# A change to a kernel

A Trainium2 kernel in Tile for eight cores. Each change is traced through the code before it is run; then its result is given, and at the end why.

## The inputs

From the reference program:

~~~python
D_MODEL = 2048
BATCH = 1
SEQ = 1024
DEPTH = 2
CHUNK = 64
Q_BLOCK = 128
N_A_LAYERS = DEPTH // 2
N_B_LAYERS = DEPTH - N_A_LAYERS
MLA_HEADS = 16
MLA_NOPE = 128
MLA_ROPE = 64
MLA_V = 128
Q_RANK = 512
KV_RANK = 512
MLA_WIDTH = MLA_HEADS * MLA_V
MLA_IN = Q_RANK + KV_RANK + MLA_ROPE + MLA_WIDTH
ROPE_THETA = 10000.0
SW_HEADS = 32
SW_KV_HEADS = 4
SW_HEAD_DIM = 64
SW_WIDTH = SW_HEADS * SW_HEAD_DIM
WINDOW = 128
WIN_CHUNKS = WINDOW // CHUNK
ALIBI_MAX_EXP = 8.0
EPS = 1e-6
NEG = -1e30
kernel_name = "yoco_mla_swa_sink_hybrid"
_drawn_inputs = setup_float32
def setup_float32(seed: int = 0) -> dict:
    key = jax.random.key(0)
    ks = jax.random.split(key, 24)
    f32 = jnp.float32
    def w(k, shape, fan_in):
        return jax.random.normal(k, shape, f32) * (fan_in ** -0.5)
    def gain(k, shape):
        return 1.0 + 0.02 * jax.random.normal(k, shape, f32)
    nA, nB = N_A_LAYERS, N_B_LAYERS
    return {
        "x": jax.random.normal(ks[0], (BATCH, SEQ, D_MODEL), f32),
        "a_norm_g": gain(ks[1], (nA, D_MODEL)),
        "a_w_in": w(ks[2], (nA, D_MODEL, MLA_IN), D_MODEL),
        "a_q_norm_g": gain(ks[3], (nA, Q_RANK)),
        "a_w_uq": w(ks[4], (nA, Q_RANK, MLA_HEADS * (MLA_NOPE + MLA_ROPE)), Q_RANK),
        "a_kv_norm_g": gain(ks[5], (nA, KV_RANK)),
        "a_w_ukv": w(ks[6], (nA, KV_RANK, MLA_HEADS * (MLA_NOPE + MLA_V)), KV_RANK),
        "a_qn_g": gain(ks[7], (nA, MLA_NOPE)),
        "a_qr_g": gain(ks[8], (nA, MLA_ROPE)),
        "a_kn_g": gain(ks[9], (nA, MLA_NOPE)),
        "a_kr_g": gain(ks[10], (nA, MLA_ROPE)),
        "a_w_o": w(ks[11], (nA, MLA_WIDTH, D_MODEL), MLA_WIDTH),
        "kv_norm_g": gain(ks[12], (D_MODEL,)),
        "w_kv": w(ks[13], (D_MODEL, 2 * SW_KV_HEADS * SW_HEAD_DIM), D_MODEL),
        "k_norm_g": gain(ks[14], (SW_HEAD_DIM,)),
        "b_norm_g": gain(ks[15], (nB, D_MODEL)),
        "b_w_in": w(ks[16], (nB, D_MODEL, 2 * SW_WIDTH), D_MODEL),
        "b_q_norm_g": gain(ks[17], (nB, SW_HEAD_DIM)),
        "b_sinks": 0.5 * jax.random.normal(ks[18], (nB, SW_HEADS), f32),
        "b_w_o": w(ks[19], (nB, SW_WIDTH, D_MODEL), SW_WIDTH),
    }
def setup_float32(seed=0):
    import zlib
    import numpy as np
    out = dict(_drawn_inputs(seed))
    spreads = {}
    factors = {'a_norm_g': 8.0,
     'a_q_norm_g': 8.0,
     'a_kv_norm_g': 8.0,
     'a_qn_g': 8.0,
     'a_qr_g': 8.0,
     'a_kn_g': 8.0,
     'a_kr_g': 8.0,
     'kv_norm_g': 8.0,
     'k_norm_g': 8.0,
     'b_norm_g': 8.0,
     'b_q_norm_g': 8.0,
     'b_sinks': 5.718}
    for name, (base, spread) in spreads.items():
        noise = np.random.default_rng([zlib.crc32(name.encode()), seed]).standard_normal(out[name].shape)
        drawn = base * np.exp(spread * noise) if base else spread * noise
        out[name] = __import__('jax').numpy.asarray(drawn.astype(out[name].dtype))
    for name, factor in factors.items():
        out[name] = (out[name] * factor).astype(out[name].dtype)
    return out
def setup_inputs():
    return {k: jnp.asarray(v).astype(jnp.bfloat16) for k, v in setup_float32(0).items()}
~~~

## The kernel

This version passes the check below. Parts that the changes do not touch are left out, as marked.

~~~python
import numpy as np
import concourse.bass as bass
import concourse.tile as tile
from concourse import mybir
ALL8 = ("core_a", "core_b", "hbm")
GROUPS = [list(range(8))]
F32 = mybir.dt.float32
F16 = mybir.dt.float16
BF16 = mybir.dt.bfloat16
AF = mybir.ActivationFunctionType
ALU = mybir.AluOpType
AX = mybir.AxisListType
# ... lines 13 to 20 left out
def _tables():
# ... lines 22 to 38 left out
    nsl = np.broadcast_to(-slopes.reshape(8, 1, 4), (8, 128, 4)).copy()
# ... lines 40 to 44 left out
def kernel(tc, ins, outs):
# ... lines 46 to 65 left out
    from contextlib import ExitStack
    from concourse.replica_groups import get_cc_xor_peer_info
    incs = [sum(bin(get_cc_xor_peer_info(c * 8 + r, r).peer_dma_mask).count("1") for r in range(1, 8)) for c in range(16)]
    st = ExitStack()
    with st:
        wpool = st.enter_context(tc.sbuf_pool(name="wp", bufs=10))
        cp = st.enter_context(tc.sbuf_pool(name="cp", bufs=1))
        sa = st.enter_context(ExitStack())
        A = sa.enter_context(tc.sbuf_pool(name="A", bufs=1))
        ps_mm = st.enter_context(tc.psum_pool(name="ps_mm", bufs=2))
        ps_tr = st.enter_context(tc.psum_pool(name="ps_tr", bufs=2))
        PEONLY = {mybir.EngineType.PE}
        PAD = {mybir.EngineType.PE, mybir.EngineType.Activation, mybir.EngineType.DVE, mybir.EngineType.Pool}
        def hold(load, after):
            if after is not None:
# ... lines 81 to 83 left out
        def wload(srcs, after=None, hfs=(0, 1)):
# ... lines 85 to 99 left out
        def wat(tiles, dt=BF16):
            return lambda kt: (tiles[kt // 8][:] if dt is BF16 else tiles[kt // 8][:].bitcast(dt))[:, kt % 8, :]
# ... lines 102 to 163 left out
        def silu_gm(pool, psum, n, fs=None):
            gm = pool.tile([128, n], F32, name="gm")
            if fs is None:
                nc.vector.tensor_scalar_max(out=gm[:], in0=psum, scalar1=-40.0)
            else:
                nc.vector.tensor_scalar(out=gm[:], in0=psum, scalar1=fs, scalar2=-40.0, op0=ALU.mult, op1=ALU.max)
            return gm
        def silu_act(pool, gm, n, dst, eng=None):
            e = pool.tile([128, n], F32, name="ge", bufs=1)
            nc.scalar.activation(out=e[:], in_=gm[:], func=AF.Exp, scale=-1.0)
            nc.scalar.activation(out=e[:], in_=e[:], func=AF.Ln, bias=one[:], scale=1.0)
            nc.scalar.activation(out=e[:], in_=e[:], func=AF.Exp, scale=-1.0)
            (eng or nc.gpsimd).tensor_tensor(out=dst, in0=gm[:], in1=e[:], op=ALU.mult)
# ... lines 177 to 182 left out
        cc = st.enter_context(
            tc.collective(replica_groups=GROUPS, shared_outs=[kv_all[:], q_all[:], o_rcv[:]], sems=15)
        )
        with tc.sbuf_pool(name="A2", bufs=2) as A2, tc.psum_pool(name="psS", bufs=2) as psS:
# ... lines 187 to 197 left out
            def cnorm(p, g, name):
# ... lines 199 to 206 left out
                for b in range(2):
                    sl = slice(b * 256, b * 256 + 256)
                    nc.scalar.copy(out=hl[:, 0, sl], in_=cg[:, sl])
# ... lines 210 to 213 left out
            def ctrans(hl, dst, v):
# ... lines 215 to 217 left out
                if v == 0:
                    nc.scalar.copy(out=dst[:, 0:512], in_=pt[:])
# ... lines 220 to 238 left out
                pt = ps_tr.tile([128, 4, 128], BF16, name="pt", tag="tr")
# ... lines 240 to 251 left out
            with tc.manual_schedule(engines=PAD):
                wz = A.tile([128, 512], BF16, name="wz")
                nc.vector.memset(wz[:], 0.0)
                pz = ps_mm.tile([128, 512], F32, name="pmm", tag="mm")
# ... lines 256 to 260 left out
                pkv = ps_mm.tile([128, 512], F32, name="pmm", tag="mm")
                pkr = ps_mm.tile([128, 512], F32, name="pmm", tag="mm")
# ... lines 263 to 273 left out
                nc.vector.tensor_reduce(out=ssx[:], in_=ssx4[:], axis=AX.X, op=ALU.add)
                nc.vector.tensor_scalar(out=epsr[:], in0=ssx[:], scalar1=EPS / 2048, scalar2=EPS * EPS, op0=ALU.mult, op1=ALU.add)
# ... lines 276 to 280 left out
                hl = cnorm(pkv, g_ckv, "kv")
                pcq = ps_mm.tile([128, 512], F32, name="pmm", tag="mm")
                latent_mm(pcq, w_cq, 512, 0, 3)
                ptk = ps_tr.tile([128, 128], F16, name="ptk", tag="tr")
                nc.tensor.transpose(out=ptk[:], in_=krh[:], identity=id16[:])
                nc.scalar.copy(out=kv_my[:, 1024:1152], in_=ptk[:])
                latent_mm(pcq, w_cq, 512, 3, 4)
                ctrans(hl, kv_my, 0)
                latent_mm(pcq, w_cq, 512, 4, 5)
                ctrans(hl, kv_my, 1)
                xr = A.tile([128, 2048], F16, name="xr", tag="osnd")
                nc.vector.tensor_scalar_mul(out=xr[:], in0=xb[:], scalar1=rx[:])
                latent_mm(pcq, w_cq, 512, 5, 16)
                hlq = cnorm(pcq, g_cq, "q")
                h16 = A.tile([128, 16, 128], F16, name="h16", tag="hh")
                px = psS.tile([128, 16, 128], F16, name="px", tag="S0", bufs=1)
                for kt in range(16):
                    nc.tensor.transpose(out=px[:, kt, :], in_=xr[:, kt * 128 : kt * 128 + 128], identity=id16[:])
            gates, sgb, pgs = {}, {}, {}
            def gate_load(b, after):
                t = wpool.tile([128, 16, 256], BF16, name="w", tag="w")
                for q in range(2):
                    ld = nc.sync.dma_start(
                        out=t[:, q * 8 : q * 8 + 8, :],
                        in_=w_in[q * 1024 : q * 1024 + 1024, 1088 + b * 256 : 1344 + b * 256].rearrange("(k p) n -> p k n", p=128),
                    )
                    hold(ld, after)
                gates[b] = t
            inc = cc.remote_dma_broadcast_einops(kv_all[:], kv_my[:], remote_sem=cc.sems[0], repeat="R p f -> S p R f")
            cc.wait_inc(cc.sems[0], inc, acquire=[kv_all[:]])
            kv_trig = cc.last_trigger
            hold(nc.sync.dma_start(out=w_uq_t[:], in_=w_uq.rearrange("(k p) n -> p k n", p=128)), kv_trig)
            def gate(b, k0=0, k1=16):
                if k0 == 0:
                    pgs[b] = ps_mm.tile([128, 512], F32, name="pmm", tag="mm")
# ... lines 316 to 324 stand in the diff
                for j in range(2):
                    nc.tensor.transpose(out=pt[:, j, :], in_=sgb[b][:, j * 128 : j * 128 + 128], identity=id16[:])
                nc.scalar.copy(out=sgT[:, b * 2 : b * 2 + 2, :], in_=pt[:])
            KT = A.tile([128, 4, 1024], F16, name="KT")
            V = A.tile([128, 8, 256], F16, name="V", tag="lv")
            o_snd = A.tile([128, 8, 256], F16, name="o_snd", tag="osnd")
            R, QTs, Ss, Os, PTs = {}, {}, {}, {}, {}
            PK, PQ, KS = {}, {}, {}
            def projK(t):
                pk = ps_mm.tile([128, 512], F32, name="pmm", tag="mm")
                for v in range(2):
                    for k in range(4):
                        nc.tensor.matmul(
                            pk[:, 0:256],
                            kv_all[:, t, (v * 4 + k) * 128 : (v * 4 + k + 1) * 128],
                            w_ukv_t[:, k, :].rearrange("p (h c) -> p h c", h=2)[:, :, 0:128],
                            start=(v + k == 0), stop=(v == 1 and k == 3),
                        )
                for k in range(4):
                    nc.tensor.matmul(
                        pk[:, 256:512],
                        kv_all[:, t, k * 128 : (k + 1) * 128],
                        w_ukv_t[:, k, :].rearrange("p (h c) -> p h c", h=2)[:, :, 128:256],
                        start=(k == 0), stop=(k == 3),
                    )
                PK[t] = pk
            def projQ(t):
                pq = ps_mm.tile([128, 512], F32, name="pmm", tag="mm")
                for v in range(2):
                    for k in range(4):
                        nc.tensor.matmul(
                            pq[:, 0:384],
                            q_all[:, t, (v * 4 + k) * 128 : (v * 4 + k + 1) * 128],
                            w_uq_t[:, k, :],
                            start=(v + k == 0), stop=(v == 1 and k == 3),
                        )
                PQ[t] = pq
            def normK_act(t):
                pk = PK[t]
                sk = A2.tile([128, 2], F32, name="sk")
                for h in range(2):
                    nc.scalar.activation(out=junk[:, 0:128], in_=pk[:, h * 128 : h * 128 + 128], func=AF.Square, accum_out=sk[:, h : h + 1])
                rk = rsqrt(A2, sk[:], 2, 1.0 / 128, "rk")
                ks = A2.tile([128, 4, 128], F16, name="ks", bufs=3)
# ... lines 369 to 371 left out
            def normK_dve(t):
                pk = PK.pop(t)
# ... lines 374 to 382 left out
            def normQ(t, rope=None):
                rope = rope or nc.gpsimd
                pq = PQ.pop(t)
                sq = A2.tile([128, 4], F32, name="sqs")
# ... lines 387 to 391 left out
                rq = rsqrt(A2, sq[:], 4, 1.0 / 128, "rq")
                qs = A2.tile([128, 2, 128], F16, name="qs")
                qr = A2.tile([128, 2, 64], F32, name="qr")
                for h in range(2):
                    nc.vector.scalar_tensor_tensor(
                        out=qr[:, h, :], in0=pq[:, h * 192 + 128 : h * 192 + 192], scalar=rq[:, 2 + h : 3 + h], in1=gqr[:], op0=ALU.mult, op1=ALU.mult
                    )
                for h in range(2):
                    nc.vector.scalar_tensor_tensor(
                        out=qs[:, h, :], in0=pq[:, h * 192 : h * 192 + 128], scalar=rq[:, h : 1 + h], in1=gqk[:], op0=ALU.mult, op1=ALU.mult
                    )
                qa = A2.tile([128, 2, 64], F32, name="qa")
                qb = A2.tile([128, 2, 64], F32, name="qb")
                cb = lambda lo, hi: cs_t[:, t, lo:hi].unsqueeze(1).to_broadcast([128, 2, hi - lo])
                rope.tensor_tensor(out=qb[:, :, 0:32], in0=qr[:, :, 32:64], in1=cb(64, 96), op=ALU.mult)
                rope.tensor_tensor(out=qb[:, :, 32:64], in0=qr[:, :, 0:32], in1=cb(96, 128), op=ALU.mult)
                rope.tensor_tensor(out=qa[:], in0=qr[:], in1=cb(0, 64), op=ALU.mult)
                qrd = A2.tile([128, 2, 2, 64], F16, name="qrd")
                for d in range(2):
                    rope.tensor_tensor(out=qrd[:, :, d, :], in0=qa[:], in1=qb[:], op=ALU.add)
                R[t] = (qs, qrd)
            def transK(t):
                ks, _ = KS.pop(t)
                pt = ps_tr.tile([128, 512], F16, name="ptk4", tag="tr")
                for j in range(4):
                    nc.tensor.transpose(out=pt[:, j * 128 : j * 128 + 128], in_=ks[:, j, :], identity=id16[:])
                nc.vector.tensor_copy(out=KT[:, :, t * 128 : t * 128 + 128], in_=pt[:].rearrange("p (a b) -> p a b", a=4))
            def transQ(t):
                qs, qrd = R.pop(t)
                pt = ps_tr.tile([128, 512], F16, name="ptq4", tag="tr")
                for h in range(2):
                    nc.tensor.transpose(out=pt[:, h * 128 : h * 128 + 128], in_=qs[:, h, :], identity=id16[:])
                for h in range(2):
                    nc.tensor.transpose(out=pt[:, 256 + h * 128 : 384 + h * 128], in_=qrd[:, h, :, :].rearrange("p a b -> p (a b)"), identity=id16[:])
                QT = A2.tile([128, 4, 128], F16, name="QT")
                nc.scalar.copy(out=QT[:].rearrange("p a b -> p (a b)"), in_=pt[:])
                QTs[t] = QT
# ... lines 429 to 441 stand in the diff
            units = [(t, h) for t in range(6) for h in range(2)] + [(6, 0), (7, 0), (6, 1), (7, 1)]
            slot = {u: i % 2 for i, u in enumerate(units)}
            def scores(t, h):
                QT = QTs[t]
                nk = (t + 1) * 128
                S = psS.tile([128, 1024], F32, name="S", tag="S%d" % slot[t, h], bufs=1)
                for k0 in range(0, nk, 512):
                    k1 = min(nk, k0 + 512)
                    last = k1 == nk
                    nc.tensor.matmul(S[:, k0:k1], QT[:, h, :], KT[:, h, k0:k1], start=True, stop=False)
                    nc.tensor.matmul(S[:, k0:k1], QT[:, h, :], KT[:, 2 + h, k0:k1], start=False, stop=False)
                    nc.tensor.matmul(S[:, k0:k1], QT[:, 2 + h, :], kv_all[:, k0 // 128 : k1 // 128, 1024:1152], start=False, stop=not last)
                    if last:
                        nc.tensor.matmul(S[:, nk - 128 : nk], m1, m2, start=False, stop=True)
                nm = A2.tile([128, 1], F32, name="nm%d" % slot[t, h])
                nc.vector.tensor_reduce(out=nm[:], in_=S[:, 0:nk], axis=AX.X, op=ALU.max, negate=True)
                Ss[t, h] = (S, nm)
            def smax(t, h):
                S, nm = Ss[t, h]
                nk = (t + 1) * 128
                P = A2.tile([128, 1024], F16, name="P%d" % slot[t, h], bufs=1)
                l = A2.tile([128, 1], F32, name="l%d" % slot[t, h])
                nc.scalar.activation(out=P[:, 0:nk], in_=S[:, 0:nk], func=AF.Exp, bias=nm[:], accum_out=l[:])
                Ss[t, h] = (S, P, l)
            def ptrans(t, h):
                S, P, l = Ss[t, h]
                nk = (t + 1) * 128
                pt = ps_tr.tile([128, 1024], F16, name="ptp", tag="tr")
                for j in range(t + 1):
                    nc.tensor.transpose(out=pt[:, j * 128 : j * 128 + 128], in_=P[:, j * 128 : j * 128 + 128], identity=id16[:])
                PT = A2.tile([128, 1024], F16, name="PT%d" % slot[t, h], bufs=1)
                nc.vector.tensor_copy(out=PT[:, 0:nk], in_=pt[:, 0:nk])
                rl = A2.tile([128, 1], F32, name="rl%d" % slot[t, h])
                nc.vector.reciprocal(out=rl[:], in_=l[:])
                PTs[t, h] = (PT, rl)
            def pv(t, h):
                S, P, l = Ss.pop((t, h))
                PT, rl = PTs.pop((t, h))
                po = ps_tr.tile([128, 128], F32, name="po", tag="tr")
                for j in range(t + 1):
                    nc.tensor.matmul(po[:], PT[:, j * 128 : j * 128 + 128], V[:, j, h * 128 : h * 128 + 128], start=(j == 0), stop=(j == t))
                if h == 0:
                    Os[t] = A2.tile([128, 256], F16, name="ob", bufs=3)
                nc.scalar.activation(out=Os[t][:, h * 128 : h * 128 + 128], in_=po[:], func=AF.Copy, scale=rl[:])
            def otr(t):
                o = Os.pop(t)
# ... lines 488 to 505 left out
            with tc.manual_schedule(engines=PAD):
# ... lines 507 to 559 left out
                gate_act(0)
                for t in range(5):
# ... lines 562 to 571 left out
                    else:
                        gate_act(t)
# ... lines 574 to 584 left out
                    if t == 0:
                        gate_tr(0)
                        gate(1)
                        gate_act(1)
                    if t == 1:
                        gate_tr(1)
                    if t == 2:
                        gate(2)
                        gate_act(2)
# ... lines 594 to 601 left out
                transQ(7)
                smax(6, 0)
                wkv_scale(0, 4)
                pv(5, 0)
                gate_act(5)
                scores(7, 0)
                ptrans(5, 1)
                otr(4)
                gate_tr(4)
                wkv_scale(4, 8)
                pv(5, 1)
                smax(7, 0)
                scores(6, 1)
                ptrans(6, 0)
                gate(6)
                smax(6, 1)
                wkv_scale(8, 12)
                pv(6, 0)
                otr(5)
                gate_act(6)
                scores(7, 1)
                ptrans(7, 0)
                wkv_scale(12, 16)
                gate_tr(5)
                pv(7, 0)
                smax(7, 1)
                ptrans(6, 1)
                otr1([6, 7], 0)
                inc0 = o_send(0)
                pv(6, 1)
                ptrans(7, 1)
                gate(7, 0, 8)
                gate_tr(6)
                pv(7, 1)
                gate(7, 8, 12)
                otr1([6, 7], 1)
# ... lines 638 to 657 stand in the diff
                for kt in range(k0, k1):
                    nc.vector.tensor_scalar_mul(out=w_in2(kt), in0=w_bin(kt), scalar1=gT[:, 32 + kt : 33 + kt])
            x1 = B.tile([128, 2048], F32, name="x1")
            ss = B.tile([128, 4], F32, name="ss4")
            jk = B.tile([128, 512], BF16, name="jk")
            s0 = B.tile([128, 1], F32, name="s0")
            is0 = B.tile([128, 1], F32, name="is0")
            snd3 = B.tile([128, 514], F16, name="snd3")
            pieces = [q_all[:, :, 0:512], q_all[:, :, 512:1024], kv_all[:, :, 0:512], kv_all[:, :, 512:1026]]
            xss = {}
            def wo_ev(b):
                sl = slice(b * 512, b * 512 + 512)
                p = pws.pop(b)
                nc.vector.tensor_add(out=x1[:, sl], in0=p[:], in1=xb[:, sl])
                nc.scalar.activation(out=jk[:], in_=x1[:, sl], func=AF.Square, accum_out=ss[:, b : b + 1])
                if b == 0:
                    t0 = B.tile([128, 1], F32, name="t0")
                    nc.vector.scalar_tensor_tensor(out=t0[:], in0=ss[:, 0:1], scalar=4.0, in1=ssx[:], op0=ALU.mult, op1=ALU.add)
                    nc.scalar.activation(out=t0[:], in_=t0[:], func=AF.Ln, bias=eps[:], scale=1.0 / 2048)
                    nc.scalar.activation(out=s0[:], in_=t0[:], func=AF.Exp, scale=-0.5)
                    nc.scalar.activation(out=is0[:], in_=t0[:], func=AF.Exp, scale=0.5)
                xs = B2.tile([128, 512], F16, name="xs")
                nc.vector.tensor_scalar_mul(out=xs[:], in0=x1[:, sl], scalar1=s0[:])
                xss[b] = xs
            def wo_tr(b):
                xs = xss.pop(b)
                pt = ps_tr.tile([128, 512], F16, name="ptx", tag="tr")
                for j in range(4):
                    nc.tensor.transpose(out=pt[:, j * 128 : j * 128 + 128], in_=xs[:, j * 128 : j * 128 + 128], identity=id16[:])
                if b < 3:
                    snd = B.tile([128, 512], F16, name="snd%d" % b)
                    nc.vector.tensor_copy(out=snd[:], in_=pt[:])
                else:
                    snd = snd3
                    s1 = B.tile([128, 1], F32, name="s1")
                    nc.vector.tensor_reduce(out=s1[:], in_=ss[:], axis=AX.X, op=ALU.add)
                    r1 = rsqrt(B, s1[:], 1, 1.0 / 2048, "r1")
                    f1 = B.tile([128, 1], F32, name="f1")
                    nc.vector.tensor_mul(out=f1[:], in0=r1[:], in1=is0[:])
                    nc.vector.tensor_copy(out=snd3[:, 512:513], in_=f1[:])
                    nc.vector.tensor_sub(out=snd3[:, 513:514], in0=f1[:], in1=snd3[:, 512:513])
                    nc.scalar.copy(out=snd3[:, 0:512], in_=pt[:])
                inc = cc.remote_dma_broadcast_einops(pieces[b], snd[:], remote_sem=cc.sems[3 + b], repeat="R p f -> S p R f")
                cc.wait_inc(cc.sems[3 + b], inc, acquire=[pieces[b]])
# ... lines 702 to 704 left out
            fT = B.tile([128, 8], F32, name="fT")
            efT = B.tile([128, 8], F32, name="efT")
            KA = B.tile([128, 8, 128], F16, name="KA")
            KB = B.tile([128, 8, 128], F16, name="KB")
            Va = B.tile([128, 8, 64], F16, name="Va")
            Vb = B.tile([128, 8, 64], F16, name="Vb")
            nc.gpsimd.memset(KA[:, 0, 64:128], 0.0)
            nc.gpsimd.memset(Va[64:128, 0, :], 0.0)
            o2_snd = B.tile([128, 8, 256], F16, name="o2_snd")
            SS, ON, PQ, PG, QN, QT2, SB, PT2, OG, SG = {}, {}, {}, {}, {}, {}, {}, {}, {}, {}
            nsinks = B.tile([128, 4], F32, name="nsinks")
            def f_prep():
                nc.vector.tensor_scalar_mul(out=nsinks[:], in0=sinks[:], scalar1=-1.0)
                nc.vector.tensor_add(out=fT[:], in0=kv_all[:, :, 1024], in1=kv_all[:, :, 1025])
                rf = B.tile([128, 8], F32, name="rf")
                nc.vector.reciprocal(out=rf[:], in_=fT[:])
                nc.vector.scalar_tensor_tensor(out=efT[:], in0=rf[:], scalar=EPS, in1=rf[:], op0=ALU.mult, op1=ALU.mult)
            def qkv(t, k0, k1):
                if k0 == 0:
                    PQ[t] = ps_mm.tile([128, 512], F32, name="pmm", tag="mm")
                p = PQ[t]
                for kt in range(k0, k1):
                    nc.tensor.matmul(p[:, 0:256], h2(kt, t), w_in2(kt)[:, 0:256], start=(kt == 0), stop=False)
                    nc.tensor.matmul(p[:, 256:384], h2(kt, t), wkv16[:, kt, :], start=False, stop=(kt == 15))
            QA = {}
            def qn_act(t):
                p = PQ[t]
                sq = B2.tile([128, 320], F32, name="sq")
# ... lines 733 to 735 left out
            def qn_red(t):
                sq = QA.pop(t)
                s5 = B2.tile([128, 5], F32, name="s5")
                nc.vector.tensor_reduce(out=s5[:], in_=sq[:].rearrange("p (h d) -> p h d", d=64), axis=AX.X, op=ALU.add)
                nc.scalar.activation(out=s5[:], in_=s5[:], func=AF.Ln, bias=efT[:, t : t + 1], scale=1.0 / 64)
                r5 = B2.tile([128, 5], F32, name="r5")
# ... lines 742 to 746 left out
            def qn_fin(t):
                p = PQ.pop(t)
                r5 = QA.pop(t)
                qn = B2.tile([128, 6, 64], F16, name="qn")
# ... lines 751 to 757 left out
            def T(t):
                qn = QN.pop(t)
                pt = ps_tr.tile([128, 3, 128], F16, name="ptq2", tag="tr")
                for j in (2, 0, 1):
                    nc.tensor.transpose(out=pt[:, j, :], in_=qn[:, 2 * j : 2 * j + 2, :].rearrange("p a b -> p (a b)"), identity=id16[:])
                qt = B2.tile([128, 2, 128], F16, name="QT2")
                nc.vector.tensor_copy(out=KB[:, t, :], in_=pt[:, 2, :])
                nc.vector.tensor_copy(out=qt[:], in_=pt[:, 0:2, :])
                nc.vector.tensor_copy(out=KA[:, t, 0:64], in_=pt[:, 2, 0:64])
                if t + 1 < NT:
                    nc.gpsimd.tensor_copy(out=KA[:, t + 1, 64:128], in_=KB[:, t, 64:128])
                QT2[t] = qt
            def S2(t):
                qt = QT2.pop(t)
                S = [psB.tile([128, 2, 128], F32, name="S2%d" % e) for e in range(2)]
                for h in range(4):
                    o0 = (h % 2) * 64
                    nc.tensor.matmul(S[h % 2][0:64, h // 2, :], qt[o0 : o0 + 64, h // 2, 0:64], KA[o0 : o0 + 64, t, :], start=True, stop=True)
                    nc.tensor.matmul(S[h % 2][64:128, h // 2, :], qt[o0 : o0 + 64, h // 2, 64:128], KB[o0 : o0 + 64, t, :], start=True, stop=True)
                SS[t] = S
            MM = {}
            def sm_sb(t):
                S = SS.pop(t)
                sb = B2.tile([128, 4, 128], F32, name="sb")
                for h in range(4):
                    nc.vector.scalar_tensor_tensor(
                        out=sb[:, h, :], in0=dist[:, min(t, 1), :], scalar=nsl[:, h : h + 1], in1=S[h % 2][:, h // 2, :], op0=ALU.mult, op1=ALU.add
                    )
                MM[t] = sb
            def sm_max(t):
                sb = MM[t]
                m4 = B2.tile([128, 4], F32, name="m4")
                nc.vector.tensor_reduce(out=m4[:], in_=sb[:], axis=AX.X, op=ALU.max)
                MM[t] = (sb, m4)
            def sm_nm(t):
# ... lines 793 to 822 stand in the diff
                    nc.tensor.matmul(po[0:64, h, :], PT[:, h, 0:64], Va[:, t, :], start=True, stop=True)
                    nc.tensor.matmul(po[64:128, h, :], PT[:, h, 64:128], Vb[:, t, :], start=True, stop=True)
                on = B2.tile([128, 4, 64], F16, name="on", bufs=5)
                nc.vector.tensor_tensor(out=on[:], in0=po[:], in1=rl[:].unsqueeze(2).to_broadcast([128, 4, 64]), op=ALU.mult)
                ON[t] = on
            def og2(t, pr=(0, 1), eng=None):
                if t not in OG:
                    OG[t] = B2.tile([128, 256], F16, name="og2", bufs=4)
                c0, n = pr[0] * 128, len(pr) * 128
                (eng or nc.vector).tensor_tensor(
                    out=OG[t][:, c0 : c0 + n], in0=ON[t][:].rearrange("p a b -> p (a b)")[:, c0 : c0 + n], in1=SG[t, pr[0]], op=ALU.mult
                )
            GM = {}
            def gate2(key, k0=0, k1=16):
                if key not in PG:
                    if key == (1,):
                        PG[key] = psB.tile([128, 256], F32, name="po2", tag="po2")
                    elif key[0] == 6:
                        PG[key] = ps_mm.tile([128, 512], F32, name="pmm", tag="mm")[:, 0:256]
                    else:
                        PG[key] = psB.tile([128, 256], F32, name="pg", tag="pg")
                p = PG[key]
                if len(key) == 1:
                    for kt in range(k0, k1):
                        nc.tensor.matmul(p[:], h2(kt, key[0]), w_in2(kt)[:, 256:512], start=(kt == 0), stop=(kt == 15))
                else:
                    t0_, t1_, pr = key
                    for u in range(k0 * 2, k1 * 2):
                        kt = u % 16
                        nc.tensor.matmul(
                            p[:, u // 16 * 128 : u // 16 * 128 + 128], h2(kt, (t0_, t1_)[u // 16]), w_in2(kt)[:, 256 + pr * 128 : 384 + pr * 128],
                            start=(kt == 0), stop=(kt == 15),
                        )
            def gm2(key):
                p = PG.pop(key)
                gm = B2.tile([128, 256], F32, name="gm")
                ts = key[:1] if len(key) == 1 else key[:2]
                n = 256 // len(ts)
                for i, t in enumerate(ts):
                    nc.vector.tensor_scalar(
                        out=gm[:, i * n : i * n + n], in0=p[:, i * n : i * n + n], scalar1=fT[:, t : t + 1], scalar2=-40.0, op0=ALU.mult, op1=ALU.max
                    )
                GM[key] = gm
            def silu2(key, eng=None):
                sg = B2.tile([128, 256], F16, name="sg2", bufs=5)
                silu_act(B2, GM.pop(key), 256, sg[:], eng)
                if len(key) == 1:
                    SG[key[0], 0] = sg[:]
                else:
                    SG[key[0], key[2]] = sg[:, 0:128]
                    SG[key[1], key[2]] = sg[:, 128:256]
            def G2(t, pr=(0, 1)):
                og = OG[t]
                pt = ps_tr.tile([128, 256], F16, name="ptg2", tag="tr")
                for j in pr:
                    nc.tensor.transpose(out=pt[:, j * 128 : j * 128 + 128], in_=og[:, j * 128 : j * 128 + 128], identity=id16[:])
                c0, n = pr[0] * 128, len(pr) * 128
                nc.vector.tensor_copy(out=o2_snd[:, t, c0 : c0 + n], in_=pt[:, c0 : c0 + n])
            def G2p(ts, j):
                pt = ps_tr.tile([128, 512], F16, name="ptg2", tag="tr")
                for i, t in enumerate(ts):
                    nc.tensor.transpose(out=pt[:, i * 128 : i * 128 + 128], in_=OG[t][:, j * 128 : j * 128 + 128], identity=id16[:])
                nc.vector.tensor_copy(
                    out=o2_snd[:, ts[0] : ts[0] + len(ts), j * 128 : j * 128 + 128],
                    in_=pt[:, 0 : len(ts) * 128].rearrange("p (a b) -> p a b", b=128),
                )
            def o2_send(h):
                return cc.remote_dma_broadcast_einops(
                    o_rcv[:, :, h * 128 : h * 128 + 128], o2_snd[:, :, h * 128 : h * 128 + 128], remote_sem=cc.sems[(7, 14)[h]], rearrange="R p S f -> S p R f"
                )
            def o2_wait(h, inc):
# ... lines 894 to 904 stand in the diff
                        start=(kt == 0), stop=(kt == 15),
                    )
# ... lines 907 to 941 stand in the diff
                qkv(1, 12, 16)
                qn_act(1)
                gate2((0,), 12, 16)
# ... lines 945 to 964 stand in the diff
                    qkv(i, 8, 12)
# ... lines 966 to 971 stand in the diff
                        O2(i - 3)
                        if i < 7:
                            og2(i - 3, eng=nc.gpsimd)
                    if i >= 4:
                        G2(i - 4)
                    if g is not None:
                        gate2((g,), 8, 16)
                    S2(i - 1)
                    sm_sb(i - 1)
                    qn_red(i)
                    sm_max(i - 1)
                    qn_fin(i)
# ... lines 984 to 1036 stand in the diff
            for b, (c0, n) in enumerate(spans):
                sl = slice(c0, c0 + n)
                if b >= 2:
                    bwo_mm(b, 0)
                bwo_mm(b, 1)
                p = pbw[b]
                ob = B2.tile([128, 512], BF16, name="ob")
                nc.vector.tensor_add(out=ob[:, 0:n], in0=p[:, 0:n], in1=x1[:, sl])
                oall = (kv_all, q_all)[c0 // 1024][:].bitcast(BF16)[:, :, c0 % 1024 : c0 % 1024 + n]
                nc.sync.dma_start(out=orow[:, 0, sl], in_=ob[:, 0:n])
                for arm in tc.SwitchCoreId([mybir.EngineType.Pool], n=128):
                    me = arm.logical % 8
                    if me == 0:
                        cc.wait_inc(cc.sems[8 + b], incs[arm.logical // 8], acquire=[oall])
                    else:
                        peer = get_cc_xor_peer_info(arm.logical, me)
                        cc.remote_dma(
                            oall[:, me, :], ob[:, 0:n], remote_sem=cc.sems[8 + b],
                            pid=peer.peer_pid, routing_id=peer.peer_routing_id, dma_engine_mask=peer.peer_dma_mask,
                        )
                nc.sync.dma_start(out=orow[:, 1:8, sl], in_=oall[:, 1:8, :])
~~~

## The check

Each version is built for the chip and then run in the instruction-level simulator with its race detector on. The run must end, and the outputs must be finite and agree with the reference within bounds. A version can fail by a data race, a semaphore race, a deadlock, NaN or inf, wrong values, a read of memory that it has not written, or a refusal by the build. The simulator fills memory that was never written with NaN and refuses most reads of bytes that still belong to an earlier tile. Tile gives a tile its slot at its first write; tiles of one tag take their slots in the order in which the code first writes them, while other ready work may be reordered; a deadlock over slots is found when the kernel is built. The race detector takes semaphore waits and drains, with what follows from them, as order. Queue order serves between TensorE's matmuls and transposes, except in the row-tile case below; on another engine it does not order a compute instruction's write after an earlier compute instruction's read, whatever the distance. It also counts as data races, when nothing orders them, two engines on one PSUM bank and 32-partition quadrant, reads included; two matmuls from different row tiles of one tiling mode into one bank and quadrant; and two Pool instructions in which different Q7 cores both read or both write the same 16 partitions, the cores being counted from each operand's start partition. A wait on an engine's compute instruction covers its earlier compute instructions. Most reads of SBUF or PSUM bytes last written under another tensor's name are refused, padding included.

## Change 1, to the kernel above

~~~diff
--- before.py
+++ after.py
@@ -316,9 +316,9 @@
                 p = pgs[b]
                 for kt in range(k0, k1):
                     nc.tensor.matmul(p[:, 0:256], h16[:, kt, :], gates[b][:, kt, :], start=(kt == 0), stop=(kt == 15))
-            def gate_act(b):
+            def gate_act(b, eng=None):
                 sg = cp.tile([128, 256], F16, name="sg", bufs=2)
-                silu_act(A2, silu_gm(A2, pgs.pop(b)[:, 0:256], 256), 256, sg[:])
+                silu_act(A2, silu_gm(A2, pgs.pop(b)[:, 0:256], 256), 256, sg[:], eng)
                 sgb[b] = sg
             def gate_tr(b):
                 pt = ps_tr.tile([128, 2, 128], F16, name="ptg", tag="tr")
@@ -429,13 +429,13 @@
             def wkv_scale(k0, k1):
                 for kt in range(k0, k1):
                     nc.vector.tensor_scalar_mul(out=wkv16[:, kt, :], in0=wkv[:, kt, :], scalar1=gT[:, 16 + kt : 17 + kt])
-            pws, wpools = {}, {}
+            pws = {}
             def og_prep(par, c0, c1):
                 g = sgT[:].rearrange("p (c h) f -> p c h f", h=2)[:, c0:c1, par, :]
                 nc.vector.tensor_mul(out=g, in0=o_rcv[:, c0:c1, par * 128 : par * 128 + 128], in1=g)
             def wo_mm(b, par, c0=0, c1=8):
                 if par == 0 and c0 == 0:
-                    pws[b] = wpools.get(b, ps_mm).tile([128, 512], F32, name="pmm" if b < 2 else "pw%d" % b, tag="mm" if b < 2 else "pw%d" % b)
+                    pws[b] = ps_mm.tile([128, 512], F32, name="pmm", tag="mm")
                 for c in range(c0, c1):
                     kt = c * 2 + par
                     nc.tensor.matmul(pws[b][:], sgT[:, kt, :], wo[b](kt), start=(kt == 0), stop=(kt == 15))
@@ -638,20 +638,16 @@
                 gate(7, 12, 16)
                 inc1 = o_send(1)
                 t_bin += wload(bin_srcs, cc.last_trigger, (1,))
-                gate_act(7)
                 o_wait(0, inc0)
                 og_prep(0, 0, 7)
+                gate_act(7, nc.vector)
                 wo_mm(0, 0, 0, 7)
                 gate_tr(7)
                 og_prep(0, 7, 8)
                 wo_mm(0, 0, 7, 8)
-                wo_mm(1, 0)
                 o_wait(1, inc1)
         sa.close()
-        with tc.sbuf_pool(name="B", bufs=1) as B, tc.sbuf_pool(name="B2", bufs=2) as B2, ExitStack() as psx:
-            psw_st = ExitStack()
-            psW = psw_st.enter_context(tc.psum_pool(name="psW", bufs=1))
-            wpools[2] = wpools[3] = psW
+        with tc.sbuf_pool(name="B", bufs=1) as B, tc.sbuf_pool(name="B2", bufs=2) as B2, tc.psum_pool(name="psB", bufs=1) as psB:
             w_in2 = wat(t_bin, F16)
             w_bin = wat(t_bin)
             def bin_scale(k0, k1):
@@ -793,30 +789,33 @@
                 sb, m4 = MM[t]
                 nm = B2.tile([128, 4], F32, name="nm")
                 nc.vector.scalar_tensor_tensor(out=nm[:], in0=m4[:], scalar=-1.0, in1=nsinks[:], op0=ALU.mult, op1=ALU.min)
-                es = B2.tile([128, 4], F32, name="es")
+                es = B2.tile([128, 4], F32, name="es", bufs=4)
                 nc.vector.tensor_add(out=es[:], in0=nm[:], in1=sinks[:])
                 MM[t] = (sb, nm, es)
             def sm_exp(t):
                 sb, nm, es = MM.pop(t)
                 P2 = B2.tile([128, 4, 128], F16, name="P2")
-                l4 = B2.tile([128, 4], F32, name="l4")
+                l4 = B2.tile([128, 4], F32, name="l4", bufs=4)
                 for h in range(4):
                     nc.scalar.activation(out=P2[:, h, :], in_=sb[:, h, :], func=AF.Exp, bias=nm[:, h : h + 1], accum_out=l4[:, h : h + 1])
                 nc.scalar.activation(out=es[:], in_=es[:], func=AF.Exp)
                 SB[t] = (P2, l4, es)
-            def X2(t):
+            def X2(t, eng=None):
                 P2, l4, es = SB[t]
                 pt = ps_tr.tile([128, 4, 128], F16, name="ptp2", tag="tr")
                 for h in range(4):
                     nc.tensor.transpose(out=pt[:, h, :], in_=P2[:, h, :], identity=id16[:])
                 PT = B2.tile([128, 4, 128], F16, name="PT2")
-                nc.scalar.copy(out=PT[:], in_=pt[:])
+                if eng is None:
+                    nc.scalar.copy(out=PT[:], in_=pt[:])
+                else:
+                    eng.tensor_copy(out=PT[:], in_=pt[:])
                 PT2[t] = PT
-            def O2(t):
+            def O2(t, eng=None):
                 P2, l4, es = SB.pop(t)
                 PT = PT2.pop(t)
                 rl = B2.tile([128, 4], F32, name="rl")
-                nc.gpsimd.tensor_tensor(out=l4[:], in0=l4[:], in1=es[:], op=ALU.add)
+                (eng or nc.gpsimd).tensor_tensor(out=l4[:], in0=l4[:], in1=es[:], op=ALU.add)
                 nc.vector.reciprocal(out=rl[:], in_=l4[:])
                 po = psB.tile([128, 4, 64], F32, name="po2", tag="po2")
                 for h in range(4):
@@ -894,11 +893,11 @@
                 cc.wait_inc(cc.sems[(7, 14)[h]], inc, acquire=[o_rcv[:, :, h * 128 : h * 128 + 128]])
             spans = [(0, 512), (512, 512), (1024, 512), (1536, 256), (1792, 256)]
             pbw = {}
-            def bwo_mm(b, par):
+            def bwo_mm(b, par, ca=0, cb=8):
                 c0, n = spans[b]
-                if par == 0:
+                if par == 0 and ca == 0:
                     pbw[b] = ps_mm.tile([128, 512], F32, name="pmm", tag="mm")
-                for c in range(8):
+                for c in range(ca, cb):
                     kt = 2 * c + par
                     nc.tensor.matmul(
                         pbw[b][:, 0:n], o_rcv[:, c, par * 128 : par * 128 + 128], bwo[c0 // 512](kt)[:, c0 % 512 : c0 % 512 + n],
@@ -907,35 +906,35 @@
             with tc.manual_schedule(engines=PAD):
                 og_prep(1, 0, 4)
                 og_prep(1, 4, 8)
-                bin_scale(0, 6)
                 wo_mm(0, 1)
+                bin_scale(0, 8)
                 wo_ev(0)
-                wo_mm(1, 1)
+                wo_mm(1, 0)
+                wo_mm(1, 1, 0, 4)
+                wo_tr(0)
+                wo_mm(1, 1, 4, 8)
                 wo_ev(1)
                 wo_mm(2, 0)
-                wo_tr(0)
-                bin_scale(6, 8)
-                wo_mm(2, 1, 0, 4)
                 wo_tr(1)
-                wo_mm(2, 1, 4, 8)
+                bin_scale(8, 12)
+                wo_mm(2, 1)
                 wo_ev(2)
-                bin_scale(8, 10)
                 wo_mm(3, 0)
                 wo_tr(2)
+                bin_scale(12, 16)
                 wo_mm(3, 1)
-                bin_scale(10, 12)
                 wo_ev(3)
-                psw_st.close()
-                psB = psx.enter_context(tc.psum_pool(name="psB", bufs=1))
-                qkv(0, 0, 4)
+                qkv(0, 0, 8)
                 wo_tr(3)
                 h2_trig = cc.last_trigger
-                bin_scale(12, 16)
-                qkv(0, 4, 8)
                 f_prep()
+                gate2((0,), 0, 8)
+                qkv(1, 0, 8)
+                gate2((1,), 0, 8)
                 qkv(0, 8, 12)
-                qkv(1, 0, 12)
-                gate2((0,), 0, 12)
+                qkv(1, 8, 12)
+                gate2((0,), 8, 12)
+                gate2((1,), 8, 12)
                 qkv(0, 12, 16)
                 qn_act(0)
                 qn_red(0)
@@ -945,20 +944,18 @@
                 qn_fin(0)
                 qn_red(1)
                 gm2((0,))
-                gate2((1,), 0, 8)
+                gate2((1,), 12, 16)
                 T(0)
                 qn_fin(1)
-                gate2((1,), 8, 16)
+                qkv(2, 0, 4)
                 S2(0)
                 sm_sb(0)
                 gm2((1,))
                 sm_max(0)
                 sm_nm(0)
-                silu2((0,))
-                silu2((1,))
                 for i in range(2, NT):
                     g = {3: 2, 5: 3}.get(i)
-                    qkv(i, 0, 8)
+                    qkv(i, 4 if i == 2 else 0, 8)
                     if i >= 3:
                         X2(i - 3)
                     sm_exp(i - 2)
@@ -966,6 +963,8 @@
                     T(i - 1)
                     qkv(i, 12, 16)
                     qn_act(i)
+                    if i in (2, 3, 4, 6):
+                        silu2(({2: 0, 3: 1, 4: 2, 6: 3}[i],))
                     if g is not None:
                         gate2((g,), 0, 8)
                     if i >= 3:
@@ -984,53 +983,54 @@
                     sm_nm(i - 1)
                     if g is not None:
                         gm2((g,))
-                        silu2((g,))
                 A_, B_, C_, D_ = (4, 5, 0), (6, 7, 0), (4, 5, 1), (6, 7, 1)
                 gate2(A_, 0, 8)
                 X2(5)
                 sm_exp(6)
                 gate2(A_, 8, 16)
+                gm2(A_)
+                gate2(B_, 0, 8)
                 T(7)
-                gm2(A_)
                 silu2(A_)
-                gate2(B_, 0, 8)
+                gate2(B_, 8, 16)
                 S2(7)
                 sm_sb(7)
                 sm_max(7)
                 sm_nm(7)
                 sm_exp(7)
-                O2(5)
-                gate2(B_, 8, 16)
-                X2(6)
                 gm2(B_)
-                silu2(B_)
+                O2(5, nc.vector)
+                silu2(B_, nc.vector)
                 gate2(C_, 0, 8)
-                O2(6)
+                X2(6, nc.vector)
                 og2(4, (0,))
                 og2(5, (0,))
-                X2(7)
+                gate2(C_, 8, 16)
+                O2(6, nc.vector)
                 G2p([4, 5], 0)
-                gate2(C_, 8, 16)
-                O2(7)
+                X2(7, nc.vector)
                 og2(6, (0,))
+                gate2(D_, 0, 8)
+                O2(7, nc.vector)
                 og2(7, (0,))
-                gm2(C_)
                 G2p([6, 7], 0)
                 inc0 = o2_send(0)
-                silu2(C_)
-                gate2(D_)
+                gm2(C_)
+                gate2(D_, 8, 16)
+                silu2(C_, nc.vector)
+                gm2(D_)
+                silu2(D_, nc.vector)
                 og2(4, (1,))
                 og2(5, (1,))
                 G2p([4, 5], 1)
-                gm2(D_)
-                silu2(D_, nc.vector)
                 bwo = [wat(wload([(b_wo, b * 512, 512)], h2_trig)) for b in range(4)]
                 o2_wait(0, inc0)
-                bwo_mm(0, 0)
+                bwo_mm(0, 0, 0, 4)
                 og2(6, (1,))
                 og2(7, (1,))
                 G2p([6, 7], 1)
                 inc1 = o2_send(1)
+                bwo_mm(0, 0, 4, 8)
                 bwo_mm(1, 0)
                 o2_wait(1, inc1)
             orow = out[0].rearrange("(r p) f -> p r f", p=128)
~~~

### Trace

1. The diff in order.
 - `gate_act` gains `eng`, passed to `silu_act`.
 - `wpools` goes, and all four `wo_mm` accumulators come from `ps_mm` tag "mm" (2 slots).
 - `gate_act(7, nc.vector)` moves behind `o_wait(0, inc0)` and `og_prep(0, 0, 7)`; `wo_mm(1, 0)` leaves that block.
 - `psW` is gone, and `psB` opens together with `B` and `B2`.
 - `es` and `l4` get bufs=4.
 - `X2` and `O2` take an engine; `bwo_mm` takes a c range.
 - The wo phase, the start of qkv/gate2, the place of `silu2` in the loop, and the tail are reordered.

2. PSUM space. `ps_mm` holds 2 banks and `ps_tr` 2 (its largest tile is 1024 × 2 B = 2 KiB). `psS` had S0 and S1 at 2 banks each, so 8 in all, and it closes before `psB`. `psB` has S20, S21, po2 and pg, 4 banks: 2 + 2 + 4 = 8. It fits with `psW` gone.

3. Can the two "mm" slots cycle in the wo phase? gate(6) is freed by `gate_act(6)`, so `pws[0]` has a slot while `pgs[7]` is held. `gate_act(7)` reads `pgs[7]` with a DVE op that waits on nothing from `wo_mm(0, 0, 0, 7)`. `wo_mm(1, 0)` takes that slot. `wo_mm(2, 0)` needs `wo_ev(0)`, `wo_mm(3, 0)` needs `wo_ev(1)`, `qkv(0, 0, 8)` needs `wo_ev(2)`, and `qkv(1, 0, 8)` needs `wo_ev(3)`; each stands earlier in the code. There is no cycle.

4. `gate_act(7)`. Does `og_prep(0, 0, 7)` touch anything it produces? It uses sgT chunks 0 to 6, written by `gate_tr(0..6)`, the last of them before `gate(7, 8, 12)`. `gate_tr(7)` follows `gate_act(7)`, and only then comes `og_prep(0, 7, 8)`. The multiply on DVE reads `gm` and `e`, both F32 SBUF tiles at partition 0, which is legal. sg(7) needs sg(5), which `gate_tr(5)` has read. The DVE now stands behind the exchange of half 0, but both `o_send`s are already in the code before it, so no peer waits on this. It closes.

5. Accumulation in the wo phase. `wo_mm(1, 0)` runs kt 0,2,..,14 with start at kt 0. `wo_mm(1, 1, 0, 4)` and `(4, 8)` run 1,3,5,7 and 9..15 with stop at 15; par is 1, so no new tile is taken. `wo_tr(0)` between them writes a "tr" bank. The Trainium skill's PSUM page limits a start to clearing bits of its own 2 KiB bank, so the partial sum survives. xs has 2 buffers: `wo_ev(2)` needs `wo_tr(0)` and `wo_ev(3)` needs `wo_tr(1)`, both earlier.

6. Remote writes. Does piece 0 reach a peer's `q_all` too early? `wo_tr(0)` follows `wo_ev(0)`, which needs `wo_mm(0, 1)`, which needs `og_prep(1, ...)` behind `o_wait(1, inc1)`. Peers send half 1 after their attention reads. That chain stands. Pieces still go in order 0,1,2,3 on sems 3 to 6.

7. Weights. `bin_scale` covers 0–8, 8–12 and 12–16, each kt once, all before `qkv(0, 0, 8)`. A double scale or an unscaled read is excluded.

8. First qkv/gate2. `PQ[0]` and `PQ[1]` are in mm, `(0,)` in pg, `(1,)` in po2: four banks, so interleaved groups do not clear each other. Ranges: `(0,)` 0–8, 8–12, 12–16; `(1,)` the same; qkv(1) 0–8, 8–12, 12–16. `qkv(2, 0, 4)` takes a slot after `qn_fin(0)`; the loop continues from 4 for i = 2, so `PQ[2]` is not reallocated. po2 is freed by `gm2((1,))` before O2(0) at i = 3.

9. `silu2` in the loop: i = 2→0, 3→1, 4→2, 6→3. gm has 2 buffers: `gm2((2,))` at the end of i = 3 needs gm(0), read at i = 2. `gm2((3,))` at the end of i = 5 needs gm(1), read at i = 3. Is SG ready? og2(0) at i = 3, og2(1) at 4, og2(2) at 5 each find it from an earlier trip; og2(3) at i = 6 comes after `silu2((3,))` in the same trip. Each key exists before its use.

10. Tail, es and l4. With `O2(5, nc.vector)` the DVE add stands behind `sm_nm(7)`, which first writes es(7) while es(5) and es(6) are live. Would that deadlock? Three live against 4 buffers: no. l4(5), (6), (7) are also three. P2(7) needs P2(5), read by `X2(5)`. PT(7) needs PT(5), read by O2(5) before `X2(7, nc.vector)`. Growth in SBUF is tiny.

11. Tail PSUM and PE/DVE order. pg: A is freed by `gm2(A_)` before C. mm: B takes a slot after `qn_fin(6)`, D the other or B's. po2: O2(6) needs on(5), O2(7) needs on(6), both earlier on DVE. gm: C needs A, freed by the Pool multiply; D needs B, freed by `silu2(B_, nc.vector)`. e, one buffer, passes A→B→C→D. on(4..7) are four of 5; OG 4..7 take the slots of 0..3, read by G2 up to i = 7. sg2 A..D fit in 5.

12. Operands. `eng.tensor_copy(out=PT[:], in_=pt[:])` on DVE reads F16 from PSUM and writes SBUF; the Trainium skill's PSUM page allows VectorE any read dtype at element alignment. The new DVE add has l4 and es in SBUF. No Pool op gains a PSUM operand.

13. `gate2(D_, 0, 8)` runs u 0..15, the complete first group for t = 6; `(8, 16)` runs 16..31. The second start clears bits only after the first group is done.

14. Sends. `o2_send(0)` follows `G2p([4, 5], 0)` and `G2p([6, 7], 0)`; G2(0..3) wrote the other t. `o2_send(1)` follows both j = 1 G2p calls. PE waits on half 0 at `bwo_mm(0, 0, 0, 4)` before the transposes for half 1; a peer's half 0 does not need half 1, so no cross-core cycle. `bwo_mm(0, 0, 4, 8)` has ca = 4 and keeps `pbw[0]`; `pbw[1]` takes the other slot.

15. No fault has been found. The riskiest access is the DVE first write of es(7) ahead of O2(5) on the same queue, closed by `bufs=4`. Next is the merging of four wo accumulators into two mm slots, closed by `wo_ev(0)` and `wo_ev(1)` preceding their successors. The forecast is a pass, with some doubt left for omitted lines.

Verdict before the run: it passes the check (chance of passing: 90 in 100).

### Result

The version passed the check.

## Why change 1 passed

A near version deadlocked:

~~~text
concourse.bass_interp.DeadlockException: Deadlock detected!
Tile l4_2984 (needed by I-2985, InstActivation from kernel.py::800) is waiting for a slot of tag 'l4' (without tag= or offset=, a tile's tag is its name) of pool 'B2' (bufs=2); all of that tag's slots are held by l4_2783, l4_2890.
Tile es_2981 (needed by I-2982, InstTensorTensor from kernel.py::793) is waiting for a slot of tag 'es' (without tag= or offset=, a tile's tag is its name) of pool 'B2' (bufs=2); all of that tag's slots are held by es_2756, es_2863.
If the tiles on a line above must be live at the same time, raise bufs= for their tag or give some of them another tag.
[cut]
~~~

From that version to this one:

~~~diff
--- before.py
+++ after.py
@@ -790,5 +790,5 @@
                 nm = B2.tile([128, 4], F32, name="nm")
                 nc.vector.scalar_tensor_tensor(out=nm[:], in0=m4[:], scalar=-1.0, in1=nsinks[:], op0=ALU.mult, op1=ALU.min)
-                es = B2.tile([128, 4], F32, name="es")
+                es = B2.tile([128, 4], F32, name="es", bufs=4)
                 nc.vector.tensor_add(out=es[:], in0=nm[:], in1=sinks[:])
                 MM[t] = (sb, nm, es)
@@ -796,5 +796,5 @@
                 sb, nm, es = MM.pop(t)
                 P2 = B2.tile([128, 4, 128], F16, name="P2")
-                l4 = B2.tile([128, 4], F32, name="l4")
+                l4 = B2.tile([128, 4], F32, name="l4", bufs=4)
                 for h in range(4):
                     nc.scalar.activation(out=P2[:, h, :], in_=sb[:, h, :], func=AF.Exp, bias=nm[:, h : h + 1], accum_out=l4[:, h : h + 1])
~~~

The riskiest place is the tail. `O2(5, nc.vector)` moves the add of `l4` and `es` from Pool to DVE, and it stands behind `sm_nm(7)`, whose `nc.vector.tensor_add(out=es[:], ...)` first writes es(7). At that point the adds in O2(5) and O2(6), the last readers of es(5) and es(6), have not run. Under `tc.manual_schedule` DVE keeps the code order, so with two slots es(7) waits for es(5), whose reader is the DVE add queued behind it. The line that breaks this cycle is `name="es", bufs=4`: three tiles of the tag are live, so a slot is free. `name="l4", bufs=4` also gives l4(7) a slot without waiting for O2(5).

The near version differs only in these two lines. Its message says that `es_2981`, needed by an InstTensorTensor, waits while `es_2756` and `es_2863` hold both slots; these are likely es(7), es(5) and es(6). `l4_2984`, needed by the Exp activation, waits as a consequence: l4(5) is released by O2(5)'s `nc.vector.reciprocal`, stuck behind the es write. In the printed order nothing on DVE between `sm_nm(7)` and that reciprocal needs l4(7), so the l4 wait would end once es(7) had a slot. The two runs change both lines together and do not test them apart.

Two slots served the kernel before the change, although O2(5) already followed `sm_nm(7)` there. The add ran on `nc.gpsimd`, which could release es(5) while DVE stood at es(7). The reciprocal then released l4(5).

The deciding rule, a slot given at first write and waited for while older tiles hold all of the tag's slots, comes from the check's text and the message.

On a chip. No chip run of this version is shown, and a pass in the simulator leaves that open.

The trace in hindsight. The forecast was right. Step 10 decided it: it asked whether the DVE add behind `sm_nm(7)` could deadlock and counted es(5), es(6), es(7) and l4(5), l4(6), l4(7), three of each against 4. The near run confirms that two slots for both tags fail there; it does not show that two would fail for `l4` alone.

Step 14 is false in "before the transposes for half 1": `G2p([4, 5], 1)` stands before `bwo_mm(0, 0, 0, 4)`, and only `G2p([6, 7], 1)` stands after it. Its conclusion still holds.

Steps 4 and 6 lean on the left-out bodies of `o_send` and `o_wait`, or on the acquire lists within them; the `o2_send` and `o2_wait` of step 14 are printed. The pass settles, in the simulator, the doubts about omitted lines named in step 15 and the two "mm" slots of step 3.

To carry over. When an op that is the last reader of a pool tile moves to the engine that first writes a later tile of the same tag, count the tiles live at that write in that engine's order and compare the count with bufs, for every tag the move touches.
